# A change to a kernel

A Trainium2 kernel in Tile. Each change is traced through the code before it is run; then its result is given, and at the end why.

## The inputs

From the reference program:

~~~python
D_MODEL = 2048
BATCH = 1
SEQ = 512
DEPTH = 1
DEC_BATCH = 8
DEC_SEQ = 1
PAST_LEN = 4096
PAGE_SIZE = 128
HEAD_DIM = 64
ATTN_WIDTH = D_MODEL // 2
RWKV_WIDTH = D_MODEL - ATTN_WIDTH
N_Q_HEADS = ATTN_WIDTH // HEAD_DIM
N_KV_HEADS = N_Q_HEADS // 4
GQA_REP = N_Q_HEADS // N_KV_HEADS
KV_WIDTH = N_KV_HEADS * HEAD_DIM
N_RWKV_HEADS = RWKV_WIDTH // HEAD_DIM
WINDOW = 128
BLOCK = WINDOW
D_DECAY_LORA = max(32, int(round(1.8 * RWKV_WIDTH ** 0.5 / 32)) * 32)
D_ICLR_LORA = max(32, int(round(1.8 * RWKV_WIDTH ** 0.5 / 32)) * 32)
D_GATE_LORA = max(32, int(round(0.6 * RWKV_WIDTH ** 0.8 / 32)) * 32)
RWKV_PROJ = 3 * RWKV_WIDTH + D_DECAY_LORA + D_ICLR_LORA + D_GATE_LORA
QKV_COLS = ATTN_WIDTH + 2 * KV_WIDTH
IN_COLS = QKV_COLS + RWKV_PROJ
ATTN_SPLITS = (ATTN_WIDTH, ATTN_WIDTH + KV_WIDTH, QKV_COLS)
FFN_HIDDEN = ((8 * D_MODEL + 3 * 256 - 1) // (3 * 256)) * 256
RMS_EPS = 1e-5
GN_EPS = 64e-5
NEG_INF = -1e30
_drawn_inputs = setup_inputs
def setup_inputs(seed: int = 0) -> dict:
    key = jax.random.key(seed)
    ks = iter(jax.random.split(key, 40))
    f32 = jnp.float32
    nrm = lambda shape, s: jax.random.normal(next(ks), shape, f32) * s
    L = DEPTH
    n_buf = min(WINDOW, PAST_LEN)
    d = {}
    d["x_prompt"] = nrm((BATCH, SEQ, D_MODEL), 1.0)
    d["x_sample"] = nrm((DEC_BATCH, DEC_SEQ, D_MODEL), 1.0)
    d["cache_k"] = nrm((L, DEC_BATCH, n_buf, N_KV_HEADS, HEAD_DIM), 1.0)
    d["cache_v"] = nrm((L, DEC_BATCH, n_buf, N_KV_HEADS, HEAD_DIM), 1.0)
    d["state_wkv"] = nrm((L, DEC_BATCH, N_RWKV_HEADS, HEAD_DIM, HEAD_DIM), 0.5)
    d["state_shift"] = nrm((L, DEC_BATCH, RWKV_PROJ), 1.0)
    d["c_prompt"] = nrm((BATCH, D_MODEL), 1.0)
    d["c_sample"] = nrm((DEC_BATCH, D_MODEL), 1.0)
    d["w_ada"] = nrm((L, D_MODEL, 6 * D_MODEL), 0.5 * D_MODEL ** -0.5)
    d["b_ada"] = nrm((L, 6 * D_MODEL), 0.02)
    d["g_norm_mix"] = 1.0 + nrm((L, D_MODEL), 0.02)
    d["g_norm_ffn"] = 1.0 + nrm((L, D_MODEL), 0.02)
    d["w_in"] = nrm((L, D_MODEL, IN_COLS), D_MODEL ** -0.5)
    d["w_out"] = nrm((L, D_MODEL, D_MODEL), D_MODEL ** -0.5)
    d["attn_sinks"] = nrm((L, N_Q_HEADS), 1.0)
    d["mix_shift"] = jax.random.uniform(next(ks), (L, RWKV_PROJ), f32)
    d["decay_w0"] = jax.random.uniform(next(ks), (L, RWKV_WIDTH), f32, -5.0, 0.0)
    d["decay_up"] = nrm((L, D_DECAY_LORA, RWKV_WIDTH), 0.1)
    d["iclr_a0"] = nrm((L, RWKV_WIDTH), 0.1)
    d["iclr_up"] = nrm((L, D_ICLR_LORA, RWKV_WIDTH), 0.1)
    d["gate_up"] = nrm((L, D_GATE_LORA, RWKV_WIDTH), D_GATE_LORA ** -0.5)
    d["k_k"] = 0.85 + nrm((L, RWKV_WIDTH), 0.02)
    d["k_a"] = 1.0 + nrm((L, RWKV_WIDTH), 0.02)
    d["r_k"] = nrm((L, N_RWKV_HEADS, HEAD_DIM), 0.1)
    d["ln_x_w"] = 1.0 + nrm((L, RWKV_WIDTH), 0.02)
    d["ln_x_b"] = nrm((L, RWKV_WIDTH), 0.02)
    d["w_ffn_in"] = nrm((L, D_MODEL, 2 * FFN_HIDDEN), D_MODEL ** -0.5)
    d["w_ffn_out"] = nrm((L, FFN_HIDDEN, D_MODEL), FFN_HIDDEN ** -0.5)
    d["g_norm_final"] = 1.0 + nrm((D_MODEL,), 0.02)
    return d
def setup_inputs(seed=0):
    import zlib
    import numpy as np
    out = dict(_drawn_inputs(seed))
    spreads = {}
    factors = {'g_norm_ffn': 8.0,
     'attn_sinks': 13.001,
     'ln_x_w': 24.356,
     'ln_x_b': 24.229,
     'g_norm_final': 20.134,
     'r_k': 3.323}
    for name, (base, spread) in spreads.items():
        noise = np.random.default_rng([zlib.crc32(name.encode()), seed]).standard_normal(out[name].shape)
        drawn = base * np.exp(spread * noise) if base else spread * noise
        out[name] = jnp.asarray(drawn.astype(out[name].dtype))
    for name, factor in factors.items():
        out[name] = (out[name] * factor).astype(out[name].dtype)
    return out
~~~

## The kernel

This version passes the check below. Parts that the changes do not touch are left out, as marked.

~~~python
import math
from contextlib import ExitStack
import concourse.bass as bass
import concourse.tile as tile
from concourse import mybir
F32 = mybir.dt.float32
F32R = mybir.dt.float32r
AF = mybir.ActivationFunctionType
ALU = mybir.AluOpType
PSUM = bass.MemoryType.PSUM
DRAM = bass.MemoryType.DRAM
P = 128
KD = 16
T = 512
NS = 8
HB = 260
# ... lines 17 to 25 left out
class Paced:
    def __init__(self, kern, eng, per, base):
        self.kern, self.eng, self.per, self.base = kern, eng, per, base
    def __getattr__(self, name):
        f = getattr(self.eng, name)
        def call(out, *a, **kw):
# ... lines 32 to 48 stand in the diff
        self.sync = Paced(kern, nc.sync, 0, 0)
class Kern:
    def __init__(self, tc, I, O, upto="all"):
        self.tc, self.nc, self.I, self.O, self.upto = tc, tc.nc, I, O, upto
# ... lines 53 to 58 stand in the diff
        self.cat_out, self.cat_in = set(), 0
        self.psc = None
        self.squares = [None, None]
    def nm(self, s):
        self.n += 1
        return f"{s}_{self.n}"
    def unit(self, dram, place=None, pool=None, bufs=3):
        nc = self.nc
        n = dram.shape[-1]
        raw = self.w.tile([P, 512], F32, tag="raw", bufs=3, name=self.nm("raw"))
# ... lines 69 to 71 left out
        for eng in (nc.scalar, nc.vector):
# ... lines 73 to 75 left out
    def mm3(self, ps, m, wh, wl, aH, aL, k, first, last, halves=((0, 0), (1, 1))):
        nc = self.nc
        for i, (w, a) in enumerate(((wh, aH), (wh, aL), (wl, aH))):
            for h, bank in halves:
                nc.tensor.matmul(
                    ps[:m, bank, :HB], w, a[:, k, h, :],
                    start=first and i == 0, stop=last and i == 2, skip_group_check=True,
                )
    def main_tile(self, dram, aH, aL, ncol=128):
        ps = self.ps_m.tile([P, 2, 512], F32, tag="m", name=self.nm("pm"))
        for k in range(KD):
            if k % 4 == 0:
                wh, wl = self.unit(dram[:, k * ncol:(k + 4) * ncol])
            s = slice(k % 4 * ncol, (k % 4 + 1) * ncol)
            self.mm3(ps, ncol, wh[:, s], wl[:, s], aH, aL, k, k == 0, k == KD - 1)
# ... lines 91 to 108 stand in the diff
    def start(self, gen):
        self.bg.append([gen, 0.0])
    def drain(self):
        while self.bg:
            self.pump()
    def split(self, H, L, src, ):
        nc = self.nc
        nc.scalar.copy(H, src)
        nc.vector.tensor_tensor(L, src, H.bitcast(F32), ALU.subtract)
    def aux(self, nm="pa"):
        return self.ps_a.tile([P, 512], F32, tag="a", bufs=2, name=self.nm(nm))
    def run(self):
        tc, nc, I = self.tc, self.nc, self.I
        R = dict(side="right")
        with ExitStack() as st:
            self.cp = st.enter_context(tc.tile_pool(name="const", bufs=1))
            self.w = st.enter_context(tc.tile_pool(name="wts", bufs=2))
            self.dr = st.enter_context(tc.tile_pool(name="dscr", bufs=1, space=DRAM))
# ... lines 127 to 131 left out
            self.TTd = [self.dr.tile([32, 32, 32], F32, name=f"TTd{i}") for i in range(8)]
# ... lines 133 to 135 left out
            with ExitStack() as st2:
# ... lines 137 to 139 left out
                hp = right.enter_context(tc.tile_pool(name="hp", bufs=1, **R))
                self.hH = hp.tile([P, KD, 2, HB], F32R, name="hH")
                self.hL = hp.tile([P, KD, 2, HB], F32R, name="hL")
                self.rc = left.enter_context(tc.tile_pool(name="rc", bufs=1))
                with tc.tile_pool(name="rp", bufs=1, **R) as self.rp:
# ... lines 145 to 147 left out
                    last = self.rwkv_phase()
                    while "ready" not in last:
                        self.filler()
                self.ap = right.enter_context(tc.tile_pool(name="sp", bufs=1, **R))
# ... lines 152 to 169 left out
                with tc.tile_pool(name="ap", bufs=1, **R) as self.ap:
# ... lines 171 to 175 left out
                self.fp = st.enter_context(tc.tile_pool(name="fpa", bufs=1, **R))
# ... lines 177 to 180 left out
                with tc.tile_pool(name="wk", bufs=1) as self.wk:
# ... lines 182 to 189 left out
    def load_consts(self):
        nc, I = self.nc, self.I
# ... lines 192 to 196 left out
        self.ident = cst[:, C_ID:C_ID + 128]
# ... lines 198 to 200 left out
        self.mr = cst[:, C_MR:C_MR + 32]
# ... lines 202 to 213 left out
        self.mod = self.cp.tile([P, 96, 9], F32, name="mod")
        self.G = self.cp.tile([P, 16, 9], F32, name="Gm")
        self.SC = self.cp.tile([P, 27, 2, 5], F32, name="SC")
        nc.gpsimd.memset(self.SC[:, I_G1], 0.0)
# ... lines 218 to 224 stand in the diff
        for f in range(n):
            nc.tensor.matmul(p2[:, f * 16:f * 16 + 9], res[:, f * 128:(f + 1) * 128], self.sel, start=True, stop=True)
        nc.vector.tensor_tensor(
            self.mod[:, f0:f0 + n, :],
            p2[:, :n * 16].rearrange("p (f t) -> p f t", f=n)[:, :, :9],
            self.par[:, P_BA + f0:P_BA + f0 + n].unsqueeze(2).broadcast_to([P, n, 9]),
            ALU.add,
        )
    def ada_mm(self, ps, raw, kg, c0, n):
        for j in range(4):
            self.nc.tensor.matmul(
                ps[32 * j:32 * j + 32, c0:c0 + n], self.cT[:, 4 * kg + j, :], raw[:, j * n:(j + 1) * n],
                start=kg == 0, stop=kg == 3, tile_position=(0, 32 * j), skip_group_check=True,
            )
    def ada_part(self, f):
# ... lines 240 to 248 stand in the diff
            self.done_at += 0.7
            yield
        yield from self.ada_finish(f, 2, ps)
    def h_part(self, k0, k1, xk, rstd):
# ... lines 253 to 258 left out
    def ada_gen(self):
        nc = self.px
        for c in (GT1, SH2, SC2, GT2):
            for q in range(4):
# ... lines 263 to 282 stand in the diff
                nc.tensor.transpose(p2[:, 0:128], res, self.ident)
                nc.vector.tensor_tensor(
                    self.mod[:, 4 * ci:4 * ci + 4, :], p2[:, 0:128].rearrange("p (f t) -> p f t", f=4)[:, :, 0:9],
                    self.par[:, P_BA + 4 * ci:P_BA + 4 * ci + 4].unsqueeze(2).broadcast_to([P, 4, 9]), ALU.add)
    def make_G(self, sc, g, f0=0, nf=16):
        nc = self.nc
        sl = slice(f0, f0 + nf)
# ... lines 290 to 303 left out
    def rstd_of(self, r, ps):
        nc = self.nc
        nc.scalar.activation(r, ps[:, :, :HB], AF.Sqrt, bias=self.eps_r, scale=1.0 / 2048)
        nc.vector.reciprocal(r, r)
# ... lines 308 to 318 stand in the diff
        t = self.rp.tile([P, 2, HB], F32, tag=tag, name=self.nm(tag))
        return t
    def startup(self):
        nc, I = self.nc, self.I
        xs = self.x_tiles()
        nc.sync.dma_start(self.cT[:, :, 0:9], I["c"])
# ... lines 325 to 331 left out
        ps = self.ps_m.tile([P, 2, 512], F32, tag="m", name="ssq1")
        for k in range(KD):
            sq = self.t520(("tC", "tD")[k % 2])
# ... lines 335 to 344 left out
        for _ in self.h_part(*stages[0], xk, rstd):
# ... lines 346 to 365 left out
        ps = self.ps_m.tile([P, 2, 512], F32, tag="m", name=self.nm("pm"))
# ... lines 367 to 371 left out
        ps = ps[:m]
# ... lines 373 to 379 left out
    def w_in_tile(self, idx):
# ... lines 381 to 384 left out
        ps = self.main_tile(src, self.hH, self.hL, m)
        while len(self.ring) >= 4 and self.ring[-4] not in self.used:
            self.pump()
        pc = self.new_pc(idx)
        nc.scalar.copy(pc[:m, 1:513].rearrange("p (h t) -> p h t", h=2), ps[:m, :, 0:256])
        nc.scalar.copy(self.SC[:m, idx], ps[:m, :, 255:260])
    def filler(self):
        if not self.spills:
            self.pump()
            return
# ... lines 395 to 401 stand in the diff
    def shift_mix(self, idx, d, rows=P, out=None):
        nc = self.px
        pc = self.pcs.pop(idx)
        cur = pc[:rows, 1:513]
        nc.gpsimd.tensor_tensor(d[:rows], pc[:rows, 0:512], cur, ALU.subtract)
        out = cur if out is None else out
        nc.vector.scalar_tensor_tensor(
            out, d[:rows], self.par[:rows, P_MIX + idx:P_MIX + idx + 1], cur, ALU.mult, ALU.add)
        return out
    def rwkv_phase(self):
        nc, rp, rc = self.nc, self.rp, self.rc
        self.scan = rp.tile([P, 128], F32, name="scan")
        nc.gpsimd.memset(self.scan, 1.0)
        nc.gpsimd.memset(self.scan[:, 0:128:32], 0.0)
        self.LW, self.LA = (rp.tile([P, 512], F32R, name=n) for n in ("LW", "LA"))
        self.SG0 = [rc.tile([P, 512], F32R, name=n) for n in ("SG0H", "SG0L")]
        self.TT = rc.tile([P, 1024], F32, tag="TT", name="TT").rearrange("p (q t) -> p q t", q=8)
        nc.gpsimd.memset(self.TT, 0.0)
# ... lines 420 to 435 stand in the diff
        hi, lo = slice(0, 64), slice(64, 128)
        for S, a, b in ((self.LW, hi, lo), (self.LA, lo, hi)):
            nc.scalar.copy(S[a], la[a])
            nc.vector.tensor_tensor(S[b], la[a], S[a].bitcast(F32), ALU.subtract)
        sg0, sg1 = self.shift_mix(I_G0, t512("tB")), self.shift_mix(I_G1, t512("tF"), 32)
        for t in (sg0, sg1):
            nc.scalar.activation(t, t, AF.Tanh, scale=0.5)
            nc.vector.tensor_scalar(t, t, 0.5, 0.5, ALU.mult, ALU.add)
# ... lines 444 to 450 stand in the diff
            for idx, job in ((8 + hp, self.seq(self.rwkv_prep1(d), self.rwkv_rest(d))), (hp, None),
                             (16 + hp, self.rwkv_prep2(d))):
                if idx not in self.pcs:
# ... lines 454 to 456 left out
        return pairs[-1]
# ... lines 458 to 462 left out
    def aux_c(self, half):
        if self.psc is None:
            self.psc = self.ps_a.tile([P, 2, 256], F32, bufs=1, name="psc")
        return self.psc[:, half]
# ... lines 467 to 471 left out
    def lora(self, hp, c0):
        t = self.rc.tile([P, 2, 256], F32R, tag="lf", bufs=1, name=self.nm("lf"))
        return self.unit(self.I["lora"][hp, :, c0:c0 + 256], (t[:, 0], t[:, 1]))
# ... lines 475 to 495 stand in the diff
        pa = self.aux("pa")
        for i in range(2):
            nc.tensor.matmul(pa, lw[i][:, 128:256], self.LA, start=i == 0, stop=i == 1)
        A = t512("tA")
        nc.scalar.activation(A, pw, AF.Tanh, bias=self.w0h[:, hp:hp + 1], scale=0.5)
        ta = t512("tD")
        nc.scalar.activation(ta, pa, AF.Tanh, bias=self.a0h[:, hp:hp + 1], scale=0.5)
# ... lines 503 to 509 left out
        nc.tensor.matmul(pn, self.bones, sq, start=True, stop=True)
# ... lines 511 to 514 left out
        Pi = t512("tC")
        nc.scalar.activation(Pi, B, AF.Exp, scale=-1.0)
        nc.scalar.activation(B, B, AF.Exp)
        nc.scalar.activation(A, A, AF.Exp)
        kf = t512("tH")
        nc.scalar.activation(kf, ta, AF.Identity, bias=self.kam[:, hp:hp + 1], scale=self.kah[:, hp:hp + 1])
        yield from self.recip(nrm)
        nc.vector.tensor_tensor(kf, kf, k, ALU.mult)
        nc.vector.tensor_scalar(ta, ta, 0.5, 0.5, ALU.mult, ALU.add)
        yield
        kk = nrm
        nc.vector.scalar_tensor_tensor(kk, k, col(P_KK), nrm, ALU.mult, ALU.mult)
        self.used.add(8 + hp)
# ... lines 528 to 546 stand in the diff
        pG = [self.aux("pG"), self.aux("pG")]
        for c in range(16):
# ... lines 549 to 610 stand in the diff
        nc.vector.tensor_tensor(BV, pb, v, ALU.mult)
        self.used.add(hp)
        d["ready"] = True
# ... lines 614 to 707 stand in the diff
        nc.vector.tensor_reduce(var, g3(sq), mybir.AxisListType.X, ALU.add)
        nc.scalar.activation(var, var, AF.Sqrt, bias=self.eps_g, scale=1.0 / 64)
        nc.vector.reciprocal(var, var)
        nc.vector.tensor_tensor(g3(yc), g3(yc), b3(var), ALU.mult)
        yield
        pt = self.aux("pt2")
        for q in range(4):
            nc.tensor.transpose(pt[:, q * 128:(q + 1) * 128], yc[:, q * 128:(q + 1) * 128], self.ident)
        yc = V
        nc.scalar.activation(yc, pt, AF.Identity, bias=col(P_LB), scale=col(P_LW))
        nc.gpsimd.tensor_tensor(yc, yc, BV, ALU.add)
# ... lines 719 to 726 stand in the diff
        nc.tensor.matmul(pg, wh[:, 128:256], self.SG1, start=False, stop=True)
        nc.vector.tensor_tensor(yc, yc, pg, ALU.mult)
        nc.sync.dma_start(self.catd[hp], yc)
        self.cat_out.add(hp)
        d["done"] = True
# ... lines 732 to 738 left out
    def attn_phase(self):
        nc, I, O, ap = self.nc, self.I, self.O, self.ap
# ... lines 741 to 758 left out
    def kv_gen(self):
        nc, O, ap = self.px, self.O, self.ap
        vf = []
        for gp in range(2):
            vf.append(ap.tile([P, T], F32, tag="q", bufs=4, name=self.nm("vf")))
# ... lines 764 to 778 left out
    def new_kv_sample(self):
        nc, I, O, ap = self.px, self.I, self.O, self.ap
# ... lines 781 to 791 left out
    def attn_pair(self, t, d):
        nc, I, ap = self.px, self.I, self.ap
# ... lines 794 to 801 left out
        m, nb, es, sums = sm[:, 0], sm[:, 1], sm[:, 2], sm[:, 3]
# ... lines 803 to 836 left out
        PT = ap.tile([P, 2, 4, 2, 128], F32, tag="PT", bufs=1, name=self.nm("PT"))
        for e in range(2):
            for b2 in range(2):
# ... lines 840 to 847 left out
                dst = PT[:, e, 2 * b2:2 * b2 + 2].rearrange("p b j q -> p (b j q)")
# ... lines 849 to 865 left out
    def attn_decode(self):
        nc, I, ap = self.px, self.I, self.ap
# ... lines 868 to 878 left out
        for hg in range(2):
            rows = slice(64 * hg, 64 * hg + 64)
# ... lines 881 to 893 left out
        for s4 in range(2):
# ... lines 895 to 902 left out
            for i in range(4):
                s = 4 * s4 + i
                for g in range(4):
                    gp, hg = g // 2, g % 2
                    rows = slice(64 * hg, 64 * hg + 64)
                    out = slice(32 * g, 32 * g + 32)
                    nc.tensor.matmul(psc[out, i * 128:i * 128 + 128], Q4[rows, gp, s, :],
                                     KT[gp][rows, i * 128:(i + 1) * 128], start=True, stop=True,
                                     skip_group_check=True, tile_position=(64 * hg, 32 * g))
# ... lines 912 to 946 left out
        for g in range(4):
            for b in range(2):
                ro = slice(64 * b, 64 * b + 64)
# ... lines 950 to 962 left out
    def rwkv_sample(self):
        nc, I, O, ap = self.px, self.I, self.O, self.ap
        b8 = lambda col: self.par[:, col:col + 8].unsqueeze(2).broadcast_to([P, 8, 8])
        X = ap.tile([P, 27, 8], F32, name="sX")
# ... lines 967 to 975 left out
        nc.scalar.activation(gd, gd, AF.Tanh, scale=0.5)
# ... lines 977 to 985 left out
        for i in range(4):
# ... lines 987 to 989 left out
            for j in range(2):
                hp = 2 * i + j
                kw = dict(skip_group_check=True)
# ... lines 993 to 1015 left out
        kk, kf = W6[:, 4], W6[:, 2]
# ... lines 1017 to 1048 left out
        for q in range(4):
            S_ = ap.tile([P, 1024], F32, tag="sS", bufs=1, name=self.nm("sS"))
            nc.sync.dma_start(S_, I["st"][:, q * 1024:(q + 1) * 1024])
            S = S_.rearrange("p (i j) -> p i j", j=64)
# ... lines 1053 to 1081 left out
        pY = self.aux("pYx")
        for h2 in range(2):
            rows = slice(64 * h2, 64 * h2 + 64)
# ... lines 1085 to 1101 left out
    def accumulate_half(self, o, n, ps, gt, h):
# ... lines 1103 to 1110 left out
        sq = self.fp.tile([P, 2, HB], F32, tag="sqh", bufs=2, name=self.nm("sqh"))[:, 0:n]
# ... lines 1112 to 1129 left out
    def norm_half(self, h, psum):
# ... lines 1131 to 1136 left out
        us = fp.tile([P, KD, 4], F32, tag="us", name=self.nm("us"))
# ... lines 1138 to 1191 left out
        nc, I = self.nc, self.I
# ... lines 1193 to 1204 left out
    def wout_half(self, h, kept):
        while self.cat_in < KD:
            self.pump()
        for o in range(0, KD, 2):
            mt = lambda: self.ps_m.tile([P, 2, 512], F32, tag="m", name=self.nm("po"))
            ps = mt()
            for j in range(2):
                if o + j not in kept:
                    pool = dict(pool=self.wk, bufs=6) if o in (2, 6, 10) else {}
                    u = self.unit(self.I["w_out"][o + j, :, 12 * 128:16 * 128], **pool)
                    if pool:
                        kept[o + j] = u
                wh, wl = kept.get(o + j, u)
# ... lines 1218 to 1224 stand in the diff
            if o < KD - 2:
                self.accumulate_half(o, 2, ps, GT1, h)
    def ffn_phase(self):
        tc, nc, I, O = self.tc, self.nc, self.I, self.O
        with ExitStack() as st:
# ... lines 1230 to 1232 left out
            def first_pair():
                ps = [mt("pm"), mt("pm")]
                us = [[], []]
                def half(i, h):
# ... lines 1237 to 1242 left out
                with tc.tile_pool(name="w2", bufs=1) as w2:
# ... lines 1244 to 1311 left out
            fp = st.enter_context(tc.tile_pool(name="fpb", bufs=1, side="right"))
            prev = None
            for b in range(FT // 4):
                g = []
                for j in range(4):
                    ht = 4 * b + j
                    if ht == 0:
                        pg, pu = first
# ... lines 1320 to 1323 left out
                    if ht:
                        pu = self.main_tile(I["w_fi"][2 * ht + 1], h2H, h2L)
# ... lines 1326 to 1333 left out
                prev = g
# ... lines 1335 to 1403 left out
OUTS = {
# ... lines 1405 to 1420 left out
def kernel(**inputs):
# ... lines 1422 to 1426 left out
    I = {k: nc.dram_tensor(f"in_{k}", v.shape, F32, kind="ExternalInput").ap() for k, v in arrays.items()}
    O = {k: nc.dram_tensor(f"out_{k}", s, F32, kind="ExternalOutput").ap() for k, s in OUTS.items()}
    with tile.TileContext(nc) as tc:
        Kern(tc, I, O).run()
    res = run_bass_kernel_spmd(nc, [{f"in_{k}": v for k, v in arrays.items()}], core_ids=[0])
    return unlayout(np, {k: res.results[0][f"out_{k}"] for k in OUTS})
~~~

## The check

Each version is built for the chip and then run in the instruction-level simulator with its race detector on. The run must end, and the outputs must be finite and agree with the reference within bounds. A version can fail by a data race, a semaphore race, a deadlock, NaN or inf, wrong values, a read of memory that it has not written, or a refusal by the build. The simulator fills memory that was never written with NaN and refuses most reads of bytes that still belong to an earlier tile. Tile gives a tile its slot at its first write; tiles of one tag take their slots in the order in which the code first writes them, while other ready work may be reordered; a deadlock over slots is found when the kernel is built. The race detector takes semaphore waits and drains, with what follows from them, as order. Queue order serves between TensorE's matmuls and transposes, except in the row-tile case below; on another engine it does not order a compute instruction's write after an earlier compute instruction's read, whatever the distance. It also counts as data races, when nothing orders them, two engines on one PSUM bank and 32-partition quadrant, reads included; two matmuls from different row tiles of one tiling mode into one bank and quadrant; and two Pool instructions in which different Q7 cores both read or both write the same 16 partitions, the cores being counted from each operand's start partition. A wait on an engine's compute instruction covers its earlier compute instructions. Most reads of SBUF or PSUM bytes last written under another tensor's name are refused, padding included.

## Change 1, to the kernel above

~~~diff
--- before.py
+++ after.py
@@ -32,17 +32,19 @@
             if name == "dma_start":
                 self.kern.spent(self.eng, 1.0, 1.5)
             else:
-                per = self.per
-                if name == "matmul" and a[0].dtype == F32R:
-                    per /= 4
-                self.kern.spent(self.eng, self.base + per * math.prod(out.shape[1:]), 0.1)
+                us = self.base + self.per * math.prod(out.shape[1:])
+                if name == "transpose":
+                    us = 0.12
+                elif name == "matmul":
+                    us = 0.04 if kw.get("tile_position") else us / 4 if a[0].dtype == F32R else us
+                self.kern.spent(self.eng, us, 0.1)
             return f(out, *a, **kw)
         return call
 class PacedCore:
     def __init__(self, kern):
         nc = kern.nc
         self.nc = nc
-        self.tensor = Paced(kern, nc.tensor, 0.0017, 0.06)
+        self.tensor = Paced(kern, nc.tensor, 0.002, 0.03)
         self.vector = Paced(kern, nc.vector, 0.0011, 0.08)
         self.scalar = Paced(kern, nc.scalar, 0.001, 0.2)
         self.gpsimd = Paced(kern, nc.gpsimd, 0.0023, 0.1)
@@ -53,6 +55,7 @@
         self.n = 0
         self.bg = []
         self.free, self.done_at = {}, 0.0
+        self.last, self.calls, self.every = None, 0, 1
         self.px = PacedCore(self)
         self.nada = 0
         self.sample_done = self.kv_done = self.decode_done = False
@@ -91,18 +94,24 @@
             self.pump()
         return ps
     def spent(self, eng, us, more=0.0):
-        t = max(self.free.get(eng, 0.0), self.done_at)
+        t = self.free.get(eng, 0.0)
+        if eng is not self.last:
+            t = max(t, self.done_at)
+        self.last = eng
         self.free[eng] = t + us
         self.done_at = t + us + more
     def now(self, us=0.0):
         self.free[self.nc.tensor] = self.free.get(self.nc.tensor, 0.0) + us
         return self.free[self.nc.tensor]
-    def pump(self, us=0.62):
+    def pump(self, us=0.73):
         self.now(us)
+        self.calls += 1
+        if self.calls % self.every:
+            return
         for job in list(self.bg):
             if job[1] > self.now():
                 continue
-            self.done_at = self.now()
+            self.done_at, self.last = self.now(), None
             if next(job[0], "end") == "end":
                 self.bg.remove(job)
             job[1] = self.done_at
@@ -218,7 +227,7 @@
         self.cT = self.cp.tile([P, KD, 32], F32, name="cT")
     def ada_finish(self, f0, n, ps):
         nc = self.px
-        res = self.w.tile([P, 512], F32, tag="ar", bufs=3, name=self.nm("adar"))
+        res = self.w.tile([P, 512], F32, tag="ar", bufs=2, name=self.nm("adar"))
         nc.scalar.copy(res[:, :n * 128], ps[:, :n * 128])
         yield
         p2 = self.aux("adT")
@@ -240,9 +249,10 @@
         nc = self.nc
         ps = self.aux_c(f // 2 % 2)
         for kg in range(4):
-            tag, n = (("RR", 2), ("L3", 3), ("As", 1), ("L3", 3), ("RR", 2), ("L3", 3))[self.nada % 6]
+            pool, tag, n = ((self.rc, "XA", 2), (self.rc, "TT", 1), (self.rc, "XA", 2), (self.rc, "As", 1),
+                            (self.rp, "KB", 1))[self.nada % 5]
             self.nada += 1
-            raw = self.rc.tile([P, 1024], F32, tag=tag, bufs=n, name=self.nm("araw"))
+            raw = pool.tile([P, 1024], F32, tag=tag, bufs=n, name=self.nm("araw"))
             nc.sync.dma_start(raw, self.I["w_ada1"][f // 2, kg])
             self.ada_mm(ps, raw, kg, 0, 256)
             self.spent(nc.tensor, 0.45)
@@ -263,20 +273,18 @@
                 ci = c // 4 + q
                 ps = self.hold("ada")
                 for k in range(0, KD, 2):
-                    raws = []
-                    for i in range(2):
-                        raws.append(self.w.tile([P, 512], F32, tag="ar", bufs=3, name=self.nm("ar")))
-                        nc.sync.dma_start(raws[i], self.I["w_ada2"][ci - 8, k + i])
+                    raw = self.rc.tile([P, 2, 512], F32, tag="XA", bufs=2, name=self.nm("ar"))
+                    self.nc.sync.dma_start(raw, self.I["w_ada2"][ci - 8, k:k + 2].rearrange("k p n -> p k n"))
                     for i in range(2):
                         for j in range(4):
                             self.nc.tensor.matmul(
-                                ps[32 * j:32 * j + 32, 0:128], self.cT[:, k + i, :], raws[i][:, j * 128:(j + 1) * 128],
+                                ps[32 * j:32 * j + 32, 0:128], self.cT[:, k + i, :], raw[:, i, j * 128:(j + 1) * 128],
                                 start=k + i == 0, stop=k + i == KD - 1, tile_position=(0, 32 * j), skip_group_check=True,
                             )
-                    self.spent(self.nc.tensor, 0.6)
-                    for _ in range(4):
-                        yield
-                res = self.w.tile([P, 512], F32, tag="ar", bufs=3, name=self.nm("adar"))[:, 0:128]
+                    self.spent(self.nc.tensor, 0.5)
+                    self.done_at += 2
+                    yield
+                res = self.w.tile([P, 512], F32, tag="ar", bufs=2, name=self.nm("adar"))[:, 0:128]
                 nc.scalar.copy(res, ps[:, 0:128])
                 yield
                 p2 = self.aux("adT")
@@ -308,11 +316,9 @@
         return r
     def x_tiles(self):
         tiles = []
-        for pool, tag, bufs, size, n in (
-                (self.rc, "LS", 2, 2048, 3), (self.rc, "LS", 2, 2048, 3), (self.rc, "Z", 2, 2048, 3),
-                (self.rc, "Z", 2, 2048, 3), (self.rc, "TT", 1, 1024, 1), (self.rp, "KB", 1, 1024, 1),
-                (self.rc, "V", 2, 520, 1), (self.rc, "V", 2, 520, 1)):
-            t = pool.tile([P, size], F32, tag=tag, bufs=bufs, name=self.nm("x"))
+        for tag, size, n in (("M", 1040, 2), ("M", 1040, 2), ("S", 1040, 2), ("S", 1040, 2)) + tuple(
+                (tag, size, 1) for tag, size in (("L3", 768), ("BW", 768), ("KR", 768), ("vT", 520)) for _ in range(2)):
+            t = self.rc.tile([P, size], F32, tag=tag, bufs=2, name=self.nm("x"))
             tiles.append((t[:, 0:n * 2 * HB].rearrange("p (k h t) -> p k h t", k=n, h=2), n))
         return tiles
     def t520(self, tag):
@@ -395,7 +401,7 @@
         idx, dram, scols = self.spills.pop(0)
         nc = self.nc
         ps = self.main_tile(self.I["w_in"][idx], self.hH, self.hL)
-        t = self.w.tile([P, 512], F32, tag="ar", bufs=3, name=self.nm("sp"))
+        t = self.w.tile([P, 512], F32, tag="ar", bufs=2, name=self.nm("sp"))
         nc.scalar.copy(t.rearrange("p (h t) -> p h t", h=2), ps[:, :, 0:256])
         nc.vector.tensor_copy(scols, ps[:, :, 256:260])
         nc.sync.dma_start(dram, t)
@@ -420,16 +426,8 @@
         self.As = rc.tile([P, 1024], F32, tag="As", name="As")
         self.Tt = rc.tile([P, 256], F32, name="Tt")
         self.SG1 = rc.tile([P, 512], F32R, name="SG1")
-        self.Z = [rc.tile([P, 2048], F32, tag="Z", bufs=2, name=f"Z{j}").rearrange("p (c e i) -> p c e i", c=16, e=2)
-                  for j in range(2)]
-        for z in self.Z:
-            nc.gpsimd.memset(z, 0.0)
-        self.LSs = []
-        for j in range(2):
-            ls = rc.tile([P, 2048], F32, tag="LS", bufs=2, name=f"LS{j}").rearrange("p (a c j) -> p a c j", a=2, c=16)
-            nc.gpsimd.tensor_copy(ls[0:64].rearrange("p a c j -> p (a c) j"),
-                                  self.ident[0:64, 0:64].unsqueeze(1).broadcast_to([64, 32, 64]))
-            self.LSs.append(ls)
+        self.id2 = rc.tile([P, 64], F32, name="id2")
+        nc.vector.tensor_tensor(self.id2, self.ident[:, 0:64], self.ident[:, 64:128], ALU.add)
         t512 = lambda tag: rp.tile([P, 520], F32, tag=tag, name=self.nm(tag))[:, 0:512]
         la = self.shift_mix(I_WA, t512("tA"))
         nc.scalar.activation(la[0:64], la[0:64], AF.Tanh)
@@ -444,7 +442,8 @@
         self.split(*self.SG0, sg0)
         self.split(self.SG1[0:32], self.SG1[32:64], sg1)
         nc.scalar.copy(self.SG1[64:128], self.SG1[0:64].bitcast(F32))
-        pairs = [{"ready": True, "done": True, "chain": True, "prep1": True, "solved": True}] * 3
+        self.every = 2
+        pairs = [{"ready": True, "done": True, "chain": True, "prep1": True, "solved": True, "merged": True}] * 3
         for hp in range(8):
             d = {"hp": hp, "prev": pairs[-1], "prev2": pairs[-2], "prev3": pairs[-3]}
             pairs.append(d)
@@ -475,21 +474,23 @@
     def rwkv_prep1(self, d):
         nc, I, rp, rc = self.px, self.I, self.rp, self.rc
         hp = d["hp"]
-        while not {"ready", "prep1"} <= d["prev"].keys() or "done" not in d["prev3"]:
+        while not {"ready", "prep1"} <= d["prev"].keys() or "merged" not in d["prev2"] or "done" not in d["prev3"]:
             yield
         col = lambda b: self.par[:, b + hp:b + hp + 1]
         c3 = lambda a: a.rearrange("p (c t) -> p c t", t=32)
         def t512(tag):
             t = rp.tile([P, 520], F32, tag=tag, name=self.nm(tag))
             return t[:, 0:512]
-        d["L3"] = L3 = rc.tile([P, 2, 4, 128], F32, tag="L3", bufs=3, name=self.nm("L3"))
+        L3 = rc.tile([P, 768], F32, tag="L3", bufs=2, name=self.nm("L3"))
+        d["aT"] = aT = L3[:, 0:512]
+        d["AK"] = AK = L3[:, 512:768].rearrange("p (e q s) -> p e q s", e=2, q=4)
         d["PC"] = PC = rc.tile([P, 16], F32, tag="PC", bufs=3, name=self.nm("PC"))
         lw = self.lora(hp, 0)
         sq = t512("tF")
         k = self.shift_mix(8 + hp, sq)
         nc.scalar.activation(sq, k, AF.Square, scale=col(P_KK))
-        for _ in range(3):
-            yield
+        self.done_at += 2.2
+        yield
         pw = self.aux("pw")
         for i in range(2):
             nc.tensor.matmul(pw, lw[i][:, 0:128], self.LW, start=i == 0, stop=i == 1)
@@ -528,19 +529,18 @@
         at = A
         nc.vector.scalar_tensor_tensor(at, kk, -1.0, A, ALU.mult, ALU.mult)
         yield
-        KB = rp.tile([P, 1024], F32, tag="KB", name=self.nm("KB")).rearrange("p (c a t) -> p c a t", c=16, a=2)
-        nc.gpsimd.tensor_tensor(KB[:, :, 0], c3(kf), c3(Pi), ALU.mult)
+        KB = rp.tile([P, 1024], F32, tag="KB", name=self.nm("KB")).rearrange("p (a c t) -> p a c t", a=2, c=16)
+        nc.gpsimd.tensor_tensor(KB[:, 0], c3(kf), c3(Pi), ALU.mult)
         nc.vector.tensor_tensor(kk, kk, ta, ALU.mult)
-        nc.vector.tensor_tensor(KB[:, :, 1], c3(kk), c3(Pi), ALU.mult)
+        nc.vector.tensor_tensor(KB[:, 1], c3(kk), c3(Pi), ALU.mult)
         nc.vector.tensor_copy(PC, c3(B)[:, :, 31])
         d.update(kf=kf, B=B, KB=KB, t512=t512)
         yield
-        KBc = lambda ri, c: KB[ri, c].rearrange("p a t -> p (a t)")
         AB = rc.tile([P, 8, 32], F32, tag="AB", name=self.nm("AB"))
         pT = self.aux("pT")
         for q in range(4):
             nc.tensor.transpose(pT[:, q * 128:(q + 1) * 128], at[:, q * 128:(q + 1) * 128], self.ident)
-        nc.scalar.copy(L3[:, :, :, 0:64], pT.rearrange("p (q e n) -> p e q n", q=4, e=2))
+        nc.scalar.copy(aT, pT)
         yield
         while "solved" not in d["prev"]:
             yield
@@ -549,62 +549,62 @@
             ro = slice(32 * (c % 4), 32 * (c % 4) + 32)
             for e in range(2):
                 ri = slice(64 * e, 64 * e + 64)
-                nc.tensor.matmul(pG[e][ro, c // 4 * 64:c // 4 * 64 + 64], at[ri, c * 32:(c + 1) * 32], KBc(ri, c),
+                nc.tensor.matmul(pG[e][ro, c // 4 * 64:c // 4 * 64 + 64], at[ri, c * 32:(c + 1) * 32], KB[ri, :, c],
                                  start=True, stop=True, skip_group_check=True, tile_position=(64 * e, 32 * (c % 4)))
         mab = self.ma.unsqueeze(1).broadcast_to([P, 4, 32])
         for e in range(2):
             g4 = pG[e][:, 0:256].rearrange("p (q n) -> p q n", q=4)
             nc.vector.tensor_tensor(AB[:, 4 * e:4 * e + 4], g4[:, :, 32:64], mab, ALU.mult)
-            nc.vector.tensor_tensor(L3[:, e, :, 64:96], g4[:, :, 0:32], mab, ALU.mult)
-        nc.gpsimd.memset(L3[:, :, :, 96:128], 0.0)
+            nc.vector.tensor_tensor(AK[:, e], g4[:, :, 0:32], mab, ALU.mult)
         yield
         q2 = (self.nc.gpsimd, self.nc.sync)
         q2[0].dma_start(self.ABd[hp].rearrange("(q c) t s -> (c t) q s", c=4), AB)
         for g in range(4):
             q2[g % 2].dma_start(self.As[32 * g:32 * g + 32].rearrange("p (t s) -> p t s", s=32), self.ABd[hp])
         d["prep1"] = True
+        self.done_at += 7
         yield
     def rwkv_prep2(self, d):
         nc, I, rp, rc = self.px, self.I, self.rp, self.rc
         while "kf" not in d or "done" not in d["prev2"]:
             yield
         hp, kf, B, KB, t512 = (d[n] for n in ("hp", "kf", "B", "KB", "t512"))
-        rt = t512("tC")
+        d["rt"] = rt = rc.tile([P, 520], F32, tag="RR", bufs=2, name=self.nm("RR"))[:, 0:512]
         r = self.shift_mix(hp, rt)
         col = lambda b: self.par[:, b + hp:b + hp + 1]
-        c3 = lambda a: a.rearrange("p (c t) -> p c t", t=32)
-        KBc = lambda ri, c: KB[ri, c].rearrange("p a t -> p (a t)")
-        d["RR"] = RR = rc.tile([P, 2, 512], F32, tag="RR", bufs=2, name=self.nm("RR"))
-        d["LS"] = LS = self.LSs[hp % 2]
+        b8 = lambda a: a.rearrange("p (g n) -> p g n", g=8)
+        d["BW"] = BW = rc.tile([P, 768], F32, tag="BW", bufs=2, name=self.nm("BW"))
+        d["KR"] = KR = rc.tile([P, 768], F32, tag="KR", bufs=2, name=self.nm("KR"))
         d["BV"] = BV = rc.tile([P, 520], F32, tag="BV", bufs=2, name=self.nm("BV"))[:, 0:512]
         nc.vector.tensor_tensor(rt, r, B, ALU.mult)
-        nc.gpsimd.tensor_copy(RR[0:64, 0], rt[0:64])
-        nc.scalar.dma_start(RR[0:64, 1], rt[64:128])
         d["v"] = v = rc.tile([P, 520], F32, tag="V", bufs=2, name=self.nm("V"))[:, 0:512]
         self.shift_mix(16 + hp, v, out=v)
         self.used.add(16 + hp)
         bon = r
         nc.vector.scalar_tensor_tensor(bon, r, col(P_RK), kf, ALU.mult, ALU.mult)
         yield
-        mrb = self.mr[64:128].unsqueeze(1).broadcast_to([64, 16, 32])
-        pA = [self.aux("pA"), self.aux("pA")]
-        for c in range(16):
-            for e in range(2):
-                ri = slice(64 * e, 64 * e + 64)
-                nc.tensor.matmul(pA[e][64:128, c * 32:(c + 1) * 32], KBc(ri, c), rt[ri, c * 32:(c + 1) * 32],
-                                 start=True, stop=True, skip_group_check=True, tile_position=(64 * e, 64))
+        mrb = self.mr.unsqueeze(1).broadcast_to([P, 4, 32])
+        pR = [self.aux("pR"), self.aux("pR")]
+        for a in range(2):
+            for c in range(16):
+                ro = slice(32 * (c % 4), 32 * (c % 4) + 32)
+                o = a * 128 + c // 4 * 32
+                for e in range(2):
+                    ri = slice(64 * e, 64 * e + 64)
+                    nc.tensor.matmul(pR[e][ro, o:o + 32], KB[ri, a, c], rt[ri, c * 32:(c + 1) * 32],
+                                     start=True, stop=True, skip_group_check=True, tile_position=(64 * e, 32 * (c % 4)))
         for e in range(2):
-            nc.vector.tensor_tensor(c3(RR[64:128, e]), c3(pA[e][64:128]), mrb, ALU.mult)
-        yield
-        KBf = KB.rearrange("p c a t -> p (c a t)")
-        for half in range(2):
+            for a, dst in enumerate((KR, BW)):
+                nc.vector.tensor_tensor(b8(dst)[:, 4 * e:4 * e + 4, 64:96],
+                                        pR[e][:, 128 * a:128 * a + 128].rearrange("p (q t) -> p q t", q=4), mrb, ALU.mult)
+        yield
+        for a, dst in enumerate((KR, BW)):
             pT = self.aux("pT")
-            for i in range(4):
-                c2 = (4 * half + i) * 128
-                nc.tensor.transpose(pT[:, i * 128:(i + 1) * 128], KBf[:, c2:c2 + 128], self.ident)
-            for odd in range(2):
-                nc.scalar.copy(LS[64:128, :, 8 * half + odd:8 * half + 8:2].rearrange("p e c j -> p c e j"),
-                               pT[64 * odd:64 * odd + 64].rearrange("p (c e j) -> p c e j", c=4, e=2))
+            KBf = KB[:, a].rearrange("p c t -> p (c t)")
+            for q in range(4):
+                nc.tensor.transpose(pT[:, q * 128:(q + 1) * 128], KBf[:, q * 128:(q + 1) * 128], self.ident)
+            nc.scalar.copy(b8(dst)[:, :, 0:64].rearrange("p (e q) j -> p e q j", e=2),
+                           pT.rearrange("p (q e j) -> p e q j", q=4, e=2))
             yield
         pb = self.aux("pb")
         nc.tensor.matmul(pb, self.bones, bon, start=True, stop=True)
@@ -614,94 +614,121 @@
         yield
     def rwkv_rest(self, d):
         nc, I, rc = self.px, self.I, self.rc
-        hp, L3, PC = (d[n] for n in ("hp", "L3", "PC"))
+        hp, aT, AK, PC = (d[n] for n in ("hp", "aT", "AK", "PC"))
         As = self.As.rearrange("p (t s) -> p t s", s=32)
         Tt = self.Tt.rearrange("p (j t) -> p j t", j=8)
         eng = nc.vector
         nc.gpsimd.memset(self.Tt, 0.0)
         for g in range(4):
             nc.gpsimd.memset(self.Tt[32 * g:32 * g + 32, g:256:36], 1.0)
-        for s in range(31):
-            n = 31 - s
-            m = s // 4 + 1
+        for u in range(31, 0, -1):
+            m0 = u // 4
+            m = 8 - m0
             tmp = rc.tile([P, 128], F32, tag="stmp", bufs=1, name=self.nm("stmp"))
-            tv = tmp[:, :m * n].rearrange("p (j t) -> p j t", j=m)
+            tv = tmp[:, :m * u].rearrange("p (j s) -> p j s", j=m)
             eng.tensor_tensor(
-                tv, Tt[:, 0:m, s:s + 1].broadcast_to([P, m, n]),
-                As[:, s + 1:32, s].unsqueeze(1).broadcast_to([P, m, n]), ALU.mult)
-            eng.tensor_tensor(Tt[:, 0:m, s + 1:32], Tt[:, 0:m, s + 1:32], tv, ALU.add)
-            yield
+                tv, Tt[:, m0:8, u:u + 1].broadcast_to([P, m, u]),
+                As[:, u, 0:u].unsqueeze(1).broadcast_to([P, m, u]), ALU.mult)
+            eng.tensor_tensor(Tt[:, m0:8, 0:u], Tt[:, m0:8, 0:u], tv, ALU.add)
+            if u % 2:
+                yield
         TT = self.TT
-        Td = rc.tile([P, 8, 32], F32, tag="AB", name=self.nm("Td"))
         q2 = (self.nc.gpsimd, self.nc.sync)
         for g in range(4):
             q2[g % 2].dma_start(self.TTd[hp][:, g:32:4], Tt[32 * g:32 * g + 32])
-        q2[0].dma_start(Td, self.TTd[hp].rearrange("(q c) s t -> (c s) q t", c=4))
+        for c4 in range(4):
+            q2[0].dma_start(TT[32 * c4:32 * c4 + 32, :, 32 * c4:32 * c4 + 32],
+                            self.TTd[hp].rearrange("(q c) t s -> c t q s", c=4)[c4])
         d["solved"] = True
-        yield
-        for c4 in range(4):
-            ro = slice(32 * c4, 32 * c4 + 32)
-            nc.vector.tensor_copy(TT[ro, :, 32 * c4:32 * c4 + 32], Td[ro])
-        yield
+        self.done_at += 9
+        yield
+        while "ready" not in d:
+            yield
+        V, rt, BW, KR, BV = (d[n] for n in ("v", "rt", "BW", "KR", "BV"))
+        g4 = lambda a: a.rearrange("p (e q n) -> p e q n", e=2, q=4)
+        W, KR4 = g4(BW), g4(KR)
         for e in range(2):
             pu = self.aux("pu")
-            for cq in range(4):
-                nc.tensor.matmul(pu[:, cq * 128:(cq + 1) * 128], L3[:, e, cq, :], TT[:, 4 * e + cq, :],
+            for q in range(4):
+                nc.tensor.matmul(pu[:, q * 96:q * 96 + 96], TT[:, 4 * e + q, :], W[:, e, q, :],
                                  start=True, stop=True, skip_group_check=True)
-            nc.scalar.copy(L3[:, e], pu.rearrange("p (q n) -> p q n", q=4))
-            yield
-        while "ready" not in d:
-            yield
-        V, RR, LS, BV = (d[n] for n in ("v", "RR", "LS", "BV"))
-        while "chain" not in d["prev2"]:
-            yield
-        Z = self.Z[hp % 2]
-        SF = L3[0:64, 1, 0, :].rearrange("p (e i) -> p e i", e=2)
-        nc.gpsimd.memset(Z[0:64, 0], 0.0)
+            nc.scalar.copy(BW[:, 384 * e:384 * e + 384], pu[:, 0:384])
+        yield
+        M = rc.tile([P, 1040], F32, tag="M", bufs=2, name=self.nm("M"))[:, 0:1024]
+        S = rc.tile([P, 1040], F32, tag="S", bufs=2, name=self.nm("S"))[:, 0:1024].rearrange("p (c i) -> p c i", c=16)
+        vT = rc.tile([P, 520], F32, tag="vT", bufs=2, name=self.nm("vT"))[:, 0:512]
         pV = self.aux("pV")
-        for cq in range(4):
-            nc.tensor.transpose(pV[:, cq * 128:(cq + 1) * 128], V[:, cq * 128:(cq + 1) * 128], self.ident)
-        for c4 in range(4):
-            nc.scalar.copy(Z[64:96].rearrange("p (q c) e i -> p c q (e i)", c=4)[:, c4],
-                           pV[32 * c4:32 * c4 + 32].rearrange("p (q n) -> p q n", q=4))
-        yield
+        for q in range(4):
+            nc.tensor.transpose(pV[:, q * 128:(q + 1) * 128], V[:, q * 128:(q + 1) * 128], self.ident)
+        nc.scalar.copy(vT, pV)
+        M3 = M.rearrange("p (c j) -> p c j", c=16)
+        rt3 = rt.rearrange("p (c t) -> p c t", c=16)
+        aT4 = aT.rearrange("p (q e n) -> p q e n", q=4, e=2)
+        vT4 = vT.rearrange("p (q e n) -> p q e n", q=4, e=2)
+        id2 = self.id2.unsqueeze(1).broadcast_to([P, 4, 64])
+        rows = lambda c: slice(32 * (c % 4), 32 * (c % 4) + 32)
+        for e in range(2):
+            pK = self.aux("pK")
+            for c in range(16):
+                nc.tensor.matmul(pK[rows(c), c // 4 * 96:c // 4 * 96 + 96], AK[rows(c), e, c // 4], W[rows(c), e, c // 4],
+                                 start=True, stop=True, skip_group_check=True, tile_position=(32 * (c % 4), 32 * (c % 4)))
+            nc.vector.tensor_tensor(KR[:, 384 * e:384 * e + 384], KR[:, 384 * e:384 * e + 384], pK[:, 0:384], ALU.add)
+        yield
+        for h in range(2):
+            pM = [self.aux("pM"), self.aux("pM")]
+            for q in range(4):
+                for e in range(2):
+                    for i in range(2):
+                        c4 = 2 * h + i
+                        nc.tensor.matmul(pM[i][64 * e:64 * e + 64, q * 96:q * 96 + 96], aT4[rows(c4), q, e], W[rows(c4), e, q],
+                                         start=True, stop=True, skip_group_check=True, tile_position=(32 * c4, 64 * e))
+            for i in range(2):
+                pM3 = pM[i][:, 0:384].rearrange("p (q n) -> p q n", q=4)
+                cs = slice(2 * h + i, 16, 4)
+                nc.vector.tensor_tensor(M3[:, cs], pM3[:, :, 0:64], id2, ALU.add)
+                nc.vector.tensor_tensor(rt3[:, cs], rt3[:, cs], pM3[:, :, 64:96], ALU.add)
+            yield
+        d["merged"] = True
+        ph = self.aux_c(hp % 2)
         for c in range(16):
-            ps = self.aux_c(hp % 2)
-            for e, o in ((0, 96), (1, 64)):
-                nc.tensor.matmul(ps[o:o + 32, 0:64], L3[:, e, c // 4, (c % 4) * 32:(c % 4) * 32 + 32], Z[:, c, e],
-                                 start=True, stop=True, skip_group_check=True, tile_position=(0, o))
-            nc.vector.tensor_copy(Z[96:128, c, 0], ps[96:128, 0:64])
-            nc.scalar.copy(Z[96:128, c, 1], ps[64:96, 0:64])
+            ps = ph[:, c % 4 * 64:c % 4 * 64 + 64]
+            for e in range(2):
+                nc.tensor.matmul(ps[64 * e:64 * e + 64], KR4[rows(c), e, c // 4, 0:64], vT4[rows(c), c // 4, e],
+                                 start=True, stop=c == 0, skip_group_check=True, tile_position=(32 * (c % 4), 64 * e))
+            if c:
+                for e in range(2):
+                    ri = slice(64 * e, 64 * e + 64)
+                    nc.tensor.matmul(ps[ri], M3[ri, c], S[ri, c - 1],
+                                     start=False, stop=True, skip_group_check=True, tile_position=(64 * e, 64 * e))
+            nc.scalar.activation(S[:, c], ps, AF.Copy, scale=PC[:, c:c + 1])
             self.done_at += 0.2
             yield
-            dst = Z[0:64, c + 1] if c < 15 else SF
-            for e in range(2):
-                ro = slice(64 * e, 64 * e + 64)
-                nc.tensor.matmul(ps[ro, 64:128], LS[:, e, c, :], Z[:, c, e], start=True, stop=True, skip_group_check=True,
-                                 tile_position=(0, 64 * e))
-            for e in range(2):
-                ro = slice(64 * e, 64 * e + 64)
-                if e:
-                    nc.scalar.activation(dst[:, e], ps[ro, 64:128], AF.Copy, scale=PC[ro, c:c + 1])
-                else:
-                    nc.vector.tensor_scalar(dst[:, e], ps[ro, 64:128], PC[ro, c:c + 1], None, ALU.mult)
-            self.done_at += 0.2
-            yield
-        nc.gpsimd.dma_start(self.O["wkvp"][:, hp], SF)
-        pY = self.aux("pY")
+        for e in range(2):
+            nc.gpsimd.dma_start(self.O["wkvp"][:, hp, e], S[64 * e:64 * e + 64, 15])
+        pY = [self.aux("pY"), self.aux("pY")]
         for c in range(16):
             for e in range(2):
-                o = (c // 4 * 2 + e) * 64
-                nc.tensor.matmul(pY[32 * (c % 4):32 * (c % 4) + 32, o:o + 64], RR[:, e, c * 32:c * 32 + 32], Z[:, c, e],
-                                 start=True, stop=True, skip_group_check=True, tile_position=(0, 32 * (c % 4)))
+                nc.tensor.matmul(pY[e][rows(c), c // 4 * 64:c // 4 * 64 + 64], KR4[rows(c), e, c // 4, 64:96], vT4[rows(c), c // 4, e],
+                                 start=c < 4, stop=c == 0, skip_group_check=True, tile_position=(32 * (c % 4), 32 * (c % 4)))
+        for c in range(1, 16):
+            for e in range(2):
+                ri = slice(64 * e, 64 * e + 64)
+                nc.tensor.matmul(pY[e][rows(c), c // 4 * 64:c // 4 * 64 + 64], rt[ri, c * 32:c * 32 + 32], S[ri, c - 1],
+                                 start=False, stop=True, skip_group_check=True, tile_position=(64 * e, 32 * (c % 4)))
         col = lambda b: self.par[:, b + hp:b + hp + 1]
         g3 = lambda a: a.rearrange("p (g i) -> p g i", i=64)
         b3 = lambda a: a.unsqueeze(2).broadcast_to([P, 8, 64])
-        yc, sq = RR[:, 0], RR[:, 1]
-        mu, var = L3[:, 0, 0, 0:8], L3[:, 0, 0, 8:16]
-        nc.vector.tensor_reduce(mu, g3(pY), mybir.AxisListType.X, ALU.add)
+        yc, sq = M[:, 0:512], M[:, 512:1024]
+        mv = rc.tile([P, 16], F32, tag="mv", bufs=2, name=self.nm("mv"))
+        mu, var = mv[:, 0:8], mv[:, 8:16]
+        q4 = lambda a: a.rearrange("p (q i) -> p q i", q=4)
+        mq = mu.rearrange("p (q e) -> p q e", e=2)
+        for e in range(2):
+            nc.vector.tensor_reduce(mq[:, :, e], q4(pY[e][:, 0:256]), mybir.AxisListType.X, ALU.add)
         nc.vector.tensor_scalar(mu, mu, 1.0 / 64, None, ALU.mult)
-        nc.vector.tensor_tensor(g3(yc), g3(pY), b3(mu), ALU.subtract)
+        for e in range(2):
+            nc.vector.tensor_tensor(yc.rearrange("p (q e i) -> p q e i", q=4, e=2)[:, :, e], q4(pY[e][:, 0:256]),
+                                    mq[:, :, e].unsqueeze(2).broadcast_to([P, 4, 64]), ALU.subtract)
         nc.scalar.activation(sq, yc, AF.Square)
         d["chain"] = True
         yield
@@ -719,8 +746,8 @@
         wh, wl = self.lora(hp, 384)
         nc.scalar.copy(wh[64:128, 128:256], wl[64:128, 128:256].bitcast(F32))
         yield
-        for _ in range(3):
-            yield
+        self.done_at += 2.2
+        yield
         pg = self.aux("pg")
         for i, (w, g) in enumerate(((wh, self.SG0[0]), (wh, self.SG0[1]), (wl, self.SG0[0]))):
             nc.tensor.matmul(pg, w[:, 0:128], g, start=i == 0, stop=False)
@@ -1218,7 +1245,7 @@
                 for kk in range(4):
                     s = slice(kk * 128, (kk + 1) * 128)
                     self.mm3(ps, P, wh[:, s], wl[:, s], *self.cat[1], kk, kk == 0, kk == 3, ((h, j),))
-                    self.pump(0.4)
+                    self.pump(0.37)
                 if o == KD - 2:
                     self.accumulate_half(o + j, 1, ps[:, j:j + 1], GT1, h)
                     ps = mt()
~~~

### Trace

1. Hunks in order.
- `Paced`, `spent`, `pump`, `every`: Python pacing, which alters emission order only.
- Tag `ar` goes from bufs 3 to 2 in three places.
- `ada_part` and `ada_gen`: `raw` moves to tags XA, TT, As and KB.
- `x_tiles`: new tags M, S, L3, BW, KR, vT.
- `Z` and `LSs` are removed; `id2` is added.
- prep1: new `L3` (aT, AK), `KB` laid out as `a c t`, wait on "merged".
- prep2: `rt` in tag RR; tiles BW and KR; PSUM `pR` and `pT`.
- rest: reversed solve, DMA into `TT`, then `pu`, `pV`, `pK`, `pM`, the chain in `psc`, `pY` and `mv`.
- `wout_half`: pacing.

2. `x_tiles`. The k count is 4×2 + 8×1 = 16 = KD. The old count was 4×3 + 4 = 16. Each tile needs n×520 columns, and 1040, 768 and 520 all suffice. Each tag gets two tiles with bufs 2. The SBUF total cannot be formed. The printed tags lose Z and LS (32 KiB) and part of L3 and RR, and gain M, S, XA, BW, KR and vT (about 41 KiB), so the net change is small.

3. `ada_gen`. The source `k p n -> p k n` is rearranged on the DRAM side with a 512-element contiguous last dim. XA has bufs 2 at both sites and 4 KiB per tile. The `psum` flags are as before: `start=k + i == 0`, one quadrant per j.

4. Is the moving operand `KB[ri, :, c]` in `pG` legal? Its shape is [64, 2, 32] with step 512, giving 64 columns against a 64-column output. The steps stay inside the 1024-element row. Row tile e writes bank `pG[e]`. The builder's acceptance of a 3-D moving pattern is not printed.

5. prep2. `rt` is first written inside `shift_mix` as `d`. In `pR[e]`, o = a×128 + (c//4)×32 ends at 256, and there is one row tile per bank. With every matmul `start=True, stop=True`, only written-bits are cleared, and the data stays. KR and BW have 768/8 = 96 columns per group. Columns 64:96 come from `pR`, and columns 0:64 come from the `pT` copy for all 8 groups. Both tiles are fully written before `d["ready"]`.

6. Solve. At u=31, m0=7, m=1 and `tv` has 31 columns. At u=16, m0=4, m=4, 64 columns. At u=1, m=8, 8 columns. The largest m×u is 4×19 = 76 ≤ 128. `Tt` row j on group g holds t = 4j+g with its 1 at column 36j+g, matching `g:256:36`. The diagonal blocks of `TT` are written by four DMAs and the rest by the earlier `memset(self.TT, 0.0)`. The `TTd` write and read-back are ordered through Tile's dependencies on the DRAM tile.

7. `pu` uses full 128-row matmuls into 384 columns. `pK[rows(c)]` uses `tile_position=(32*(c%4), 32*(c%4))`, so each row tile owns its own quadrant. In `pM[i]`, c4 = 2h+i is fixed per tile, so each bank has one row tile. Between h=0 and h=1 the slots are reused behind the vector reads. These three close.

8. Chain, written-bits. `ph = self.aux_c(hp % 2)` is `psc[:, half]`, and `psc` is [P, 2, 256] fp32, 2 KiB, a single bank. Each c starts with `start=True` for e=0 (quadrants 0,1) and e=1 (quadrants 2,3). The accumulating `M3` matmuls follow with no `yield` in between, so the other pair's starts are not emitted inside a group.

9. Chain, row tiles within one c. At c=1 the first matmuls sit at rows 32:64 with K=32, M=64. The second matmuls sit at rows 0:64 or 64:128 with K=64, M=64, into the same bank and quadrants. These are different tile sizes, so this is not a pair of one tiling mode. Within the 64×64 mode, e=0 writes quadrants 0,1 and e=1 writes quadrants 2,3.

10. Chain, across c. The 32×64 matmul at c=0 uses row tile 0 and columns 0:64. At c=1 it uses row tile 32 and columns 64:128, at c=2 row tile 64, and at c=3 row tile 96. All write the same bank and, for a given e, the same quadrants. What orders c+1 after c? Between them stands `nc.scalar.activation(S[:, c], ps, ...)`, which waits for the matmuls of c. Tile serializes same-bank accesses of two engines within a tensor, so the matmul of c+1 waits on that activation. The same holds against the other pair's half of `psc`, because every block of matmuls is followed by its activation. This closes as long as the scheduler keeps that edge.

11. `pY`, first loop. `pY[e][rows(c)]` uses `tile_position=(32*(c%4), 32*(c%4))`, so row tile equals quadrant, and c=0, 4, 8, 12 share row tile 0 and quadrant 0. `start=c < 4` clears each quadrant once. At c=4..15 the bits are clear on new columns, so those matmuls overwrite, as the Trainium skill page "PSUM — Partial Sum Buffer" describes for disjoint columns.

12. `pY`, second loop. This is K=64, M=32 at row 64e into `pY[e]`, one row tile per bank in that mode. Against the first loop the row tiles differ (for example rows 96:128, then rows 0:64, in quadrant 3 of `pY[0]`), with only queue order between them. The tile sizes are 32×32 and 64×32, so the pair is outside "one tiling mode". The check also states that queue order does not serve across row tiles. These two matmuls write the same bytes: c=3, e=0 writes `pY[0][96:128, 0:64]` from rows 96:128, and then the second loop accumulates there from rows 0:64. No other engine touches `pY` between them, so no semaphore orders them.

13. Step 9 therefore closed too early. At c=2, e=0, the start matmul at rows 64:96 and the accumulate at rows 0:64 write the same `ps[0:64]` bytes. The second waits on the activation that wrote `S[:, 1]`, but that activation precedes the first matmul and covers only the matmuls of c=1. At c=1, e=1, rows 32:64 and rows 64:128 are likewise disjoint and both write `ps[64:128]`. The Trainium skill page "PSUM — Partial Sum Buffer" says different row tiles cannot access one bank together and that software must synchronize them. Whether a change of tile size orders the two, the Trainium skill does not say.

14. Remaining places. `S[ri, c-1]` is written by the preceding activation. `yc` and `sq` reuse `M` after the chain, and `mu` covers all (q, e). PC has bufs 3 and waits on prev3 "done". L3 has bufs 2, and its last readers (`pK`, `pM`) precede "merged" of prev2. BW, KR, RR and V wait on prev2 "done". M, S and vT follow "ready", which follows prev2 "done". No slot cycle shows.

15. Weighing. Shapes, first writes and written-bits close. The open item is the pair of matmuls from disjoint row ranges into the same PSUM bytes with queue order only, met first in the chain at c=1, e=1 of hp=0 and again in `pY`. A pass depends on the detector treating differing tile sizes as ordered, which the wording "of one tiling mode" leaves possible. The general exception for row tiles points the other way. The forecast is a data race on the `psc` bank.

Verdict before the run: it fails with a data race (chance of passing: 45 in 100).

### Result

The version passed the check. It also gave the right result on a Trainium2 chip.

## Why change 1 passed

A near version failed with a data race:

~~~text
PsumBankConflict: PSUM bank conflict (core 0): PE WRITE(pR_336_2211) and the earlier PE WRITE(pR_336_2211) both use PSUM bank 5, partitions 0-31, and nothing orders them: the earlier instruction is PE instruction #1224 and engine PE is only synchronized with PE instructions through #1211. PSUM collision: two Tensor Engine matmuls from different row tiles (stationary operands at SBUF partitions 0 and 64, tiling mode 64x32) write the same PSUM bank quadrant (partitions 0-31 and 0-31) without ordering. The PE array runs different row tiles of one tiling mode concurrently; on trn2 this is NRT error 1004 (PSUM_COLLISION) at 4 or more fp32 columns per matmul and silently wrong sums at 1-2 columns. [cut]
~~~

From that version to this one (the hunks that bear on the fault; 4 others are left out):

~~~diff
--- before.py
+++ after.py
@@ -581,16 +584,18 @@
         nc.vector.scalar_tensor_tensor(bon, r, col(P_RK), kf, ALU.mult, ALU.mult)
         yield
-        mrb = self.mr.unsqueeze(1).broadcast_to([P, 8, 32])
-        pR = self.aux("pR")
+        mrb = self.mr.unsqueeze(1).broadcast_to([P, 4, 32])
+        pR = [self.aux("pR"), self.aux("pR")]
         for a in range(2):
             for c in range(16):
                 ro = slice(32 * (c % 4), 32 * (c % 4) + 32)
+                o = a * 128 + c // 4 * 32
                 for e in range(2):
                     ri = slice(64 * e, 64 * e + 64)
-                    o = a * 256 + (4 * e + c // 4) * 32
-                    nc.tensor.matmul(pR[ro, o:o + 32], KB[ri, a, c], rt[ri, c * 32:(c + 1) * 32],
+                    nc.tensor.matmul(pR[e][ro, o:o + 32], KB[ri, a, c], rt[ri, c * 32:(c + 1) * 32],
                                      start=True, stop=True, skip_group_check=True, tile_position=(64 * e, 32 * (c % 4)))
-        for a, dst in enumerate((KR, BW)):
-            nc.vector.tensor_tensor(b8(dst)[:, :, 64:96], b8(pR[:, 256 * a:256 * a + 256]), mrb, ALU.mult)
+        for e in range(2):
+            for a, dst in enumerate((KR, BW)):
+                nc.vector.tensor_tensor(b8(dst)[:, 4 * e:4 * e + 4, 64:96],
+                                        pR[e][:, 128 * a:128 * a + 128].rearrange("p (q t) -> p q t", q=4), mrb, ALU.mult)
         yield
         for a, dst in enumerate((KR, BW)):
@@ -670,16 +675,18 @@
             nc.vector.tensor_tensor(KR[:, 384 * e:384 * e + 384], KR[:, 384 * e:384 * e + 384], pK[:, 0:384], ALU.add)
         yield
-        for q in range(4):
-            pM = self.aux("pM")
-            for c in range(4 * q, 4 * q + 4):
+        for h in range(2):
+            pM = [self.aux("pM"), self.aux("pM")]
+            for q in range(4):
                 for e in range(2):
-                    nc.tensor.matmul(pM[64 * e:64 * e + 64, c % 4 * 96:c % 4 * 96 + 96], aT4[rows(c), q, e], W[rows(c), e, q],
-                                     start=True, stop=True, skip_group_check=True, tile_position=(32 * (c % 4), 64 * e))
-            pM3 = pM[:, 0:384].rearrange("p (c n) -> p c n", c=4)
-            cs = slice(4 * q, 4 * q + 4)
-            nc.vector.tensor_tensor(M3[:, cs], pM3[:, :, 0:64], id2, ALU.add)
-            nc.vector.tensor_tensor(rt3[:, cs], rt3[:, cs], pM3[:, :, 64:96], ALU.add)
-            if q % 2:
-                yield
+                    for i in range(2):
+                        c4 = 2 * h + i
+                        nc.tensor.matmul(pM[i][64 * e:64 * e + 64, q * 96:q * 96 + 96], aT4[rows(c4), q, e], W[rows(c4), e, q],
+                                         start=True, stop=True, skip_group_check=True, tile_position=(32 * c4, 64 * e))
+            for i in range(2):
+                pM3 = pM[i][:, 0:384].rearrange("p (q n) -> p q n", q=4)
+                cs = slice(2 * h + i, 16, 4)
+                nc.vector.tensor_tensor(M3[:, cs], pM3[:, :, 0:64], id2, ALU.add)
+                nc.vector.tensor_tensor(rt3[:, cs], rt3[:, cs], pM3[:, :, 64:96], ALU.add)
+            yield
         d["merged"] = True
         ph = self.aux_c(hp % 2)
@@ -699,14 +706,14 @@
         for e in range(2):
             nc.gpsimd.dma_start(self.O["wkvp"][:, hp, e], S[64 * e:64 * e + 64, 15])
-        pY = self.aux("pY")
+        pY = [self.aux("pY"), self.aux("pY")]
         for c in range(16):
             for e in range(2):
-                o = (c // 4 * 2 + e) * 64
-                nc.tensor.matmul(pY[rows(c), o:o + 64], KR4[rows(c), e, c // 4, 64:96], vT4[rows(c), c // 4, e],
-                                 start=True, stop=c == 0, skip_group_check=True, tile_position=(32 * (c % 4), 32 * (c % 4)))
-                if c:
-                    ri = slice(64 * e, 64 * e + 64)
-                    nc.tensor.matmul(pY[rows(c), o:o + 64], rt[ri, c * 32:c * 32 + 32], S[ri, c - 1],
-                                     start=False, stop=True, skip_group_check=True, tile_position=(64 * e, 32 * (c % 4)))
+                nc.tensor.matmul(pY[e][rows(c), c // 4 * 64:c // 4 * 64 + 64], KR4[rows(c), e, c // 4, 64:96], vT4[rows(c), c // 4, e],
+                                 start=c < 4, stop=c == 0, skip_group_check=True, tile_position=(32 * (c % 4), 32 * (c % 4)))
+        for c in range(1, 16):
+            for e in range(2):
+                ri = slice(64 * e, 64 * e + 64)
+                nc.tensor.matmul(pY[e][rows(c), c // 4 * 64:c // 4 * 64 + 64], rt[ri, c * 32:c * 32 + 32], S[ri, c - 1],
+                                 start=False, stop=True, skip_group_check=True, tile_position=(64 * e, 32 * (c % 4)))
         col = lambda b: self.par[:, b + hp:b + hp + 1]
         g3 = lambda a: a.rearrange("p (g i) -> p g i", i=64)
~~~

The change breaks most easily where small matmuls from different row tiles share a PSUM bank. The deciding rule is in the message, and the check words it the same way: two matmuls from different row tiles of one tiling mode must not write one bank and quadrant unordered. The Trainium skill page "PSUM — Partial Sum Buffer" states it more widely in the AWS quotation, for any two row tiles and one bank, but its measured case is also one tiling mode.

The near version had `pR = self.aux("pR")` with `tile_position=(64 * e, 32 * (c % 4))`. At c=0, e=0 (rows 0:64) and e=1 (rows 64:128) both wrote `pR[0:32]`, at columns 0 and 128. The message names exactly that: stationary partitions 0 and 64, mode 64x32, partitions 0-31. The line `pR = [self.aux("pR"), self.aux("pR")]`, written through `pR[e]`, gives each row tile its own tile and so its own bank. `pM[i]` with fixed `c4` and `pY[e]` apply the same split; the near run stopped at `pR`, so their single-bank forms show no message (not run).

The pairs left in one quadrant with queue order only, 32x64 then 64x64 in `psc` and 32x32 then 64x32 in `pY[e]`, are of different modes and lie outside the rule. The chip run gave the right result with them.

The trace in hindsight. Step 13 went wrong: "Step 9 therefore closed too early." Step 9 was right, since the `KR4` matmul has K=32, M=64 and the `M3` matmul has K=64, M=64, two modes. Step 12 opened the error with "The check also states that queue order does not serve across row tiles", reading that short exception as covering any two disjoint row ranges. The check's own list limits the race to row tiles "of one tiling mode", and the skill's measured collision carries the same limit. The slices and `tile_position` values in the printed code give the modes. Step 15 then ranked the general wording above the specific one. The pairs that steps 12 and 13 named stand in the passing version.

Step 6's largest m×u, 4×19 = 76, holds: u=19 has m0=4, m=4 and 76, and the next largest is u=15 with m0=3, m=5 and 75. Step 2's gain of about 41 KiB for M, S, XA, BW, KR and vT is slightly high: 8.1+8.1+8+6+6+4.1 is 40.3 KiB.

To carry over. When a change packs tiled matmuls into PSUM, list for each the bank, the quadrant, the row start and the tile size (K×M).
